# A change to a kernel

A Trainium2 kernel in raw Bass for eight cores. Each change is traced through the code before it is run; then its result is given, and at the end why.

## The inputs

From the reference program:

~~~python
D_MODEL = 2048
BATCH = 2
SEQ = 8192
DEPTH = 1
CHUNK = 64
D_MIX = D_MODEL
CONV_WIDTH = D_MIX // 2
CONV_HEADS = 8
CONV_HEAD_DIM = CONV_WIDTH // CONV_HEADS
CONV_K = 3
POOL_WIDTH = D_MIX - CONV_WIDTH
POOL_WINDOWS = (2, 4, 8, 16)
N_POOL_GROUPS = len(POOL_WINDOWS)
POOL_GROUP_DIM = POOL_WIDTH // N_POOL_GROUPS
IN_PROJ_WIDTH = 3 * CONV_WIDTH + POOL_WIDTH
D_FF = ((8 * D_MODEL // 3 + 255) // 256) * 256
EPS = 1e-6
kernel_name = "hybrid_shortconv_multiscale_pool_block"
def setup_inputs(seed: int = 0) -> dict:
    key = jax.random.key(seed)
    ks = jax.random.split(key, 16)
    L = DEPTH
    def nrm(k, shape, fan_in):
        return jax.random.normal(k, shape, jnp.float32) * (fan_in ** -0.5)
    def gain(k, shape):
        return 1.0 + 0.05 * jax.random.normal(k, shape, jnp.float32)
    return {
        "x": jax.random.normal(ks[0], (BATCH, SEQ, D_MODEL), jnp.float32),
        "ln_mix_pre": gain(ks[1], (L, D_MODEL)),
        "w_in": nrm(ks[2], (L, D_MODEL, IN_PROJ_WIDTH), D_MODEL),
        "conv_w": nrm(ks[3], (L, CONV_K, CONV_WIDTH), CONV_K),
        "pool_w": nrm(ks[4], (L, N_POOL_GROUPS, POOL_GROUP_DIM, POOL_GROUP_DIM), POOL_GROUP_DIM),
        "pool_scale": gain(ks[5], (L, POOL_WIDTH)),
        "w_out": nrm(ks[6], (L, D_MIX, D_MODEL), D_MIX),
        "ln_mix_post": gain(ks[7], (L, D_MODEL)),
        "ln_ffn_pre": gain(ks[8], (L, D_MODEL)),
        "w_gate": nrm(ks[9], (L, D_MODEL, D_FF), D_MODEL),
        "w_up": nrm(ks[10], (L, D_MODEL, D_FF), D_MODEL),
        "w_down": nrm(ks[11], (L, D_FF, D_MODEL), D_FF),
        "ln_ffn_post": gain(ks[12], (L, D_MODEL)),
    }
~~~

## The kernel

This version passes the check below. Parts that the changes do not touch are left out, as marked.

~~~python
import numpy as np
import concourse.bass as bass
import concourse.mybir as mybir
from concourse.bass_utils import run_bass_kernel_spmd
from contextlib import ExitStack
F32 = mybir.dt.float32
BF16 = mybir.dt.bfloat16
AF = mybir.ActivationFunctionType
ALU = mybir.AluOpType
N_CORES = 8
D = 2048
KC = 16
TT = 512
NTILE = 4
TOK = 2048
HALO = 16
DFF = 5632
FC = 44
EPS = 1e-6
NCONST = 160
C_G0, C_G1, C_G2, C_G3, C_CONV, C_PSC, C_INV = 0, 16, 32, 48, 64, 88, 96
STD_P = 3
class Count:
    def __init__(self, sem):
        self.sem, self.n, self.value = sem, 0, {}
    def tick(self, *events):
        self.n += 1
        for ev in events:
            self.value[ev] = self.n
        return 1
    def landed(self, *events):
        self.n += 16
        for ev in events:
            self.value[ev] = self.n
        return 16
    def at(self, *event):
        return self.value[event] if PASS["real"] else 1
    def has(self, *event):
        return event in self.value
PASS = {"real": False}
class Nothing:
    def then_inc(self, sem, n):
        return self
class Queue:
    def __init__(self, engine):
        self.engine, self.past = engine, {}
    def wait_ge(self, sem, value):
        if self.engine is None or self.past.get(sem.name, 0) >= value:
            return
        self.past[sem.name] = value
        self.engine.wait_ge(sem, value)
    def matmul(self, out, **kw):
        return self.engine.matmul(out, **kw) if self.engine is not None else Nothing()
    def activation(self, **kw):
        return self.engine.activation(**kw) if self.engine is not None else Nothing()
    def tensor_tensor(self, **kw):
        return self.engine.tensor_tensor(**kw) if self.engine is not None else Nothing()
    def tensor_scalar(self, **kw):
        return self.engine.tensor_scalar(**kw) if self.engine is not None else Nothing()
    def scalar_tensor_tensor(self, **kw):
        return self.engine.scalar_tensor_tensor(**kw) if self.engine is not None else Nothing()
    def memset(self, ap, value):
        return self.engine.memset(ap, value) if self.engine is not None else Nothing()
    def dma_start(self, **kw):
        return self.engine.dma_start(**kw) if self.engine is not None else Nothing()
class Ring:
    def __init__(self, slots):
        self.slots, self.turn, self.of, self.before, self.holder = list(slots), 0, {}, {}, {}
        self.kept = set()
    def take(self, *key, lo=0, keep=False):
        for _ in range(len(self.slots) + 1):
            if self.turn < lo:
                self.turn = lo
            s = self.slots[self.turn]
            self.turn = (self.turn + 1) % len(self.slots)
            if s not in self.kept:
                break
        else:
            raise RuntimeError("no buffer is free")
        if keep:
            self.kept.add(s)
        self.of[key], self.before[key] = s, self.holder.get(s)
        self.holder[s] = key
        return s
    def give(self, *key):
        self.kept.discard(self.of[key])
    def restart(self):
        self.turn, self.holder, self.kept = 0, {}, set()
def std_plan():
    plan, ns, nx, ng = {}, 0, 0, 0
    for m in range(1, 8 * STD_P + 1):
        st, x1, xg, closed = [], [], [], False
        if m >= 2:
            while ns < KC and 8.6 + 1.45 * ns < 1.73 * m:
                st.append(ns)
                ns += 1
                closed = ns == KC
            while nx < min(KC, ns + 4):
                x1.append(nx)
                nx += 1
            if ns == KC:
                for _ in range(3):
                    if ng < KC:
                        xg.append(ng)
                        ng += 1
        plan[m] = (st, closed, x1, xg)
    assert ns == KC
    return plan, list(range(ng, KC))
STD_PLAN, STD_REST = std_plan()
N_ACC = 3
J0 = 2
SEQ = [(par, j) for par in (0, 1) for j in range(J0)] + [(par, j) for j in range(J0, 8) for par in (0, 1)]
TAIL_PAIRS = [6, 7, 5, 0, 1, 2, 3, 4]
STEP = {pj: s for s, pj in enumerate(SEQ)}
POOLED = [s for s in range(16) if SEQ[s][1] % 2 == 1]
YP_AT = {s: s + 2 if SEQ[s][1] >= J0 or SEQ[s][0] == 1 else s + 1 for s in POOLED}
YP = {n: [s for s in POOLED if YP_AT[s] == n] for n in range(18)}
PST = {n: [s for s in POOLED if YP_AT[s] + 1 == n] for n in range(18)}
GROUPS = [(kind, f) for f in range(STD_P, 22) for kind in ("g", "u")]
NG = len(GROUPS)
NEXT_AT = {n + 14 * t + 1: (t, 2 * n) for t in range(2) for n in range(8)}
CONV_OUT_AT = [3, 4, 5, 7, 8, 9, 11, 12]
N_CONV_GU = 24
STD_F = [list(range(STD_P)), list(range(STD_P - 1, -1, -1))]
HALVES = [[(f, e2) for f in STD_F[par] for e2 in range(2)] for par in range(2)]
def std_unit(p, par, f, z):
    return ("std", p, par if f == 0 else 0, f, z)
# ... lines 128 to 141 left out
    slot, before, before_sums, before_isums, turn, holder = {}, {}, [], [], [0, 1, 2, 3, 4], {}
    for st in stages:
# ... lines 144 to 152 left out
        if st[0] in ("std", "gu"):
# ... lines 154 to 159 left out
STAGES, SLOT, BEFORE, BEFORE_SUMS, BEFORE_ISUMS = unit_stages()
PLACE = {st: n for n, st in enumerate(STAGES)}
def build_program():
    nc = bass.Bass("TRN2", target_bir_lowering=False)
    xt = nc.dram_tensor("xt", [NTILE, 128, KC, TT], F32, kind="ExternalInput").ap()
    xhalo_d = nc.dram_tensor("xhalo_d", [128, KC, HALO], F32, kind="ExternalInput").ap()
    consts_d = nc.dram_tensor("consts", [128, NCONST], F32, kind="ExternalInput").ap()
    w_in_d = nc.dram_tensor("wst_in", [16, 128, 4096], F32, kind="ExternalInput").ap()
    pool_w_d = nc.dram_tensor("pool_w", [4, 256, 256], F32, kind="ExternalInput").ap()
    w_out_d = nc.dram_tensor("wst_out", [8, 128, 4096], F32, kind="ExternalInput").ap()
    w_gu_d = nc.dram_tensor("wst_gu", [44, 128, 4096], F32, kind="ExternalInput").ap()
    w_dn_d = nc.dram_tensor("wst_dn", [8, 128, 11264], F32, kind="ExternalInput").ap()
    yT = nc.dram_tensor("yT", [NTILE, 128, KC, TT], F32, kind="ExternalOutput").ap()
    wo_bf = nc.dram_tensor("wo_bf", [8, 128, 4096], BF16, kind="Internal").ap()
    wd_bf = nc.dram_tensor("wd_bf", [8, 128, 11264], BF16, kind="Internal").ap()
    rsd = nc.dram_tensor("rsd", [2, 128, TT], F32, kind="Internal").ap()
    pool_w_v = pool_w_d.rearrange("g (kc p) j -> p g kc j", p=128)
    with ExitStack() as es:
        def sb(name, shape, dt):
            return es.enter_context(nc.sbuf_tensor(name, shape, dt))
        def count(name):
            return Count(es.enter_context(nc.semaphore(name)))
        XG = sb("XG", [128, 56, TT], BF16)
        F0 = sb("F0", [128, FC, TT], BF16)
        F1 = sb("F1", [128, FC, TT], BF16)
        units = [sb(f"unit{i}", [128, 4096], BF16) for i in range(5)]
        Tt = [sb(f"tt{i}", [128, TT], F32) for i in range(10)]
# ... lines 187 to 194 left out
        banks = [es.enter_context(nc.psum_tensor(f"bank{i}", [128, TT], F32)) for i in range(8)]
        mm, ac, dv = count("mm_done"), count("act_done"), count("vec_done")
        unit_in = [count(f"unit_in{i}") for i in range(5)]
        x_in = [[count(f"x{w}_in{i}") for i in range(8)] for w in range(2)]
# ... lines 199 to 213 left out
        def ps(*key):
            return banks[bank_ring.of[key]]
        def sqv(*key):
            i = sq_ring.of.get(key, 0)
            return Tt[7 + i // 2][:].bitcast(BF16)[:, (i % 2) * TT:(i % 2 + 1) * TT]
        def sc(*key):
            return Tt[sc_ring.of.get(key, 4)]
        def gt(*key):
            return Tt[gt_ring.of.get(key, 0)]
        def cst(c):
            return consts[:, c:c + 1]
        def f32v(ap):
            return ap.bitcast(F32).rearrange("p a b -> p (a b)")
        def xg(par, k):
            return XG[:, 16 * par + k, :]
        def mixed(par, k):
            if par == 0:
                return XG[:, 32 + k, :]
            return XG[:, 48 + k, :] if k < 8 else F0[:, k - 8, :]
        def ffv(par, i):
            if par:
                lo = 2 * i if i < 4 else 2 * i + 4
                return f32v(F0[:, lo:lo + 2, :])
            if i < 12:
                return f32v(XG[:, 32 + 2 * i:34 + 2 * i, :])
            return f32v(XG[:, 2 * i:2 * i + 2, :])
        def ffv2(par, n):
            if par == 0:
                t, lo = XG, 32 + 4 * n if n < 6 else 4 * n
            else:
                t, lo = F0, 4 * n if n < 2 else 4 * n + 4
            return t[:, lo:lo + 4, :].bitcast(F32).rearrange("p (k a) b -> p k (a b)", a=2)
        def xs(k, where=0):
            return f32v(F0[:, 12 + 2 * k:14 + 2 * k, :]) if where == 0 else f32v(XG[:, 16 + 2 * k:18 + 2 * k, :])
        def xs2(n, where=0):
            t = F0[:, 12 + 4 * n:16 + 4 * n, :] if where == 0 else XG[:, 16 + 4 * n:20 + 4 * n, :]
            return t.bitcast(F32).rearrange("p (k a) b -> p k (a b)", a=2)
        def x1v(i):
            return f32v(XG[:, 2 * i:2 * i + 2, :])
        def x1v2(n):
            return XG[:, 4 * n:4 * n + 4, :].bitcast(F32).rearrange("p (k a) b -> p k (a b)", a=2)
        def nxb(i):
            return f32v((F0, F1)[i // 2][:, 40 + 2 * (i % 2):42 + 2 * (i % 2), :])
        def mov(i):
            return f32v(F1[:, 2 * i:2 * i + 2, :])
        def wide(i):
            return f32v(F1[:, 32 + 3 * i:35 + 3 * i, :])[:, 0:528]
        def vbuf(par, j):
            return f32v(F0[:, 24:27, :])[:, 0:528] if par == 1 and j >= J0 else wide(1)
        def PL(i):
            return F1[:, 12 + i, :]
        poolw = F0[:, 8:12, :].rearrange("p a b -> p (a b)").rearrange("p (g k n) -> p g k n", g=4, k=2)
        def ffa(par, f):
            return (F0, F1)[par][:, f, :]
        def unit(st):
            return units[SLOT[st]]
        def unit_at(st):
            return unit_in[SLOT[st]]
        def quad(st, n):
            return unit(st)[:, 1024 * n:1024 * n + 1024]
        def SQ(z, n):
            return units[4][:, (2 * z + n) * 1024:(2 * z + n + 1) * 1024]
        def XB(lo):
            return XG[:, lo:lo + 8, :]
        IT1, IT2, IT3 = F0[:, 36:44, :], F1[:, 20:28, :], F0[:, 28:36, :]
        def IT4(lo, hi):
            if hi <= 4:
                return F1[:, 28 + lo:28 + hi, :]
            t = Tt[lo // 2 - 2][:].bitcast(BF16).rearrange("p (k n) -> p k n", n=TT)
            return t[:, lo % 2:lo % 2 + hi - lo, :]
        def csq(i):
            t = Tt[(3, 6)[(i // 2) % 2]][:].bitcast(BF16)
            return t[:, (i % 2) * TT:(i % 2 + 1) * TT]
        def tensor_program(q):
            def bank(*key, keep=False):
                b = bank_ring.take(*key, keep=keep)
                old = bank_ring.before[key]
                if old is not None and ac.has("bank", *old):
                    q.wait_ge(ac.sem, ac.at("bank", *old))
                if old is not None and dv.has("bank", *old):
                    q.wait_ge(dv.sem, dv.at("bank", *old))
                return banks[b]
            def unit_ready(st):
                q.wait_ge(unit_at(st).sem, unit_at(st).at(*st))
            def ones_mm(out, rhs, first, end):
                return q.matmul(out, lhsT=ones[:], rhs=rhs, start=first, stop=end)
            def first_norm(t):
                b = bank("x_stat", t, keep=True)
                for kc in range(KC):
                    src = ac if kc % 2 == 0 else dv
                    q.wait_ge(src.sem, src.at("x_sq", t, kc))
                    ones_mm(b[:], sqv("x_sq", t, kc), kc == 0, kc == KC - 1).then_inc(
                        mm.sem, mm.tick(("x_stat", t, kc), ("sq", "x_sq", t, kc)))
                bank_ring.give("x_stat", t)
            def in_stage(p):
                def cols(s):
                    j = SEQ[s][1]
                    u0, u1 = ("in", p, j, 0), ("in", p, j, 1)
                    return (("C", u0, 0), ("u", u0, 1), ("v", u1, 0), ("B", u1, 1))
                def wv(st, k, col):
                    o = (2 * col + k // 8) * 1024 + (k % 8) * 128
                    return unit(st)[:, o:o + 128]
                def halos(s, keep=False):
                    b = bank("halo", s, keep=keep)
                    q.wait_ge(dv.sem, dv.at("xgh"))
                    for hi, (name, st, col) in enumerate(cols(s)[:3]):
                        unit_ready(st)
                        for k in range(KC):
                            i = q.matmul(b[:, 16 * hi:16 * hi + HALO], lhsT=wv(st, k, col), rhs=xgh[:, k, :],
                                         start=k == 0, stop=k == KC - 1)
                    i.then_inc(mm.sem, mm.tick(("halo", s)))
                def M(s, part):
                    par, j = SEQ[s]
                    if p == 0 and s == 0:
                        if part == 1:
                            return
                        bs = {c[0]: bank("in", p, s, c[0]) for c in cols(s)}
                        for two in (cols(s)[:2], cols(s)[2:]):
                            unit_ready(two[0][1])
                            for k in range(KC):
                                q.wait_ge(dv.sem, dv.at("xg", p, par, k))
                                for name, st, col in two:
                                    i = q.matmul(bs[name][:], lhsT=wv(st, k, col), rhs=xg(par, k), start=k == 0, stop=k == KC - 1)
                                    if k == KC - 1:
                                        i.then_inc(mm.sem, mm.tick(("in", p, s, name)))
                    else:
                        for name, st, col in cols(s)[2 * part:2 * part + 2]:
                            b = bank("in", p, s, name)
                            unit_ready(st)
                            for k in range(KC):
                                q.wait_ge(dv.sem, dv.at("xg", p, par, k))
                                i = q.matmul(b[:], lhsT=wv(st, k, col), rhs=xg(par, k), start=k == 0, stop=k == KC - 1)
                            done = [("in", p, s, name)]
                            if par == 1 and name == "B":
                                done += [("unit", "in", p, j, 0), ("unit", "in", p, j, 1)]
                            i.then_inc(mm.sem, mm.tick(*done))
                    if p == 0 and par == 0 and part == 0:
                        halos(s)
                def stats(s):
                    for x in PST[s]:
                        pool_stats(p, x)
                    if s >= 1:
                        head_stats(p, s - 1)
                    for x in YP[s]:
                        pool_mm(p, x)
                def plain(s, col):
                    par, j = SEQ[s]
                    name, st, c = cols(s)[col]
                    b = bank("in", p, s, name)
                    unit_ready(st)
                    for k in range(KC):
                        i = q.matmul(b[:], lhsT=wv(st, k, c), rhs=xg(par, k), start=k == 0, stop=k == KC - 1)
                    done = [("in", p, s, name)]
                    if par == 1 and name == "B":
                        done.append(("unit", "in", p, j, 1))
                        if j == 7:
                            done.append(("in_done", p, 1))
                    i.then_inc(mm.sem, mm.tick(*done))
# ... lines 372 to 396 left out
                    q.wait_ge(dv.sem, dv.at("ic22", p, j))
                    product(a, quad(st, 3), lambda k: IT4(k, k + 1)[:, 0, :], False, ("in", p, s, "u"), ("unit", "in", p, j, 0))
                    bank_ring.give("ia", p, j)
                    plain(s, 3)
                    if p == 0:
                        bank_ring.give("halo", s)
                for s in range(16):
                    if SEQ[s][1] >= J0:
                        if SEQ[s][0] == 0:
                            seven(s)
                        else:
                            plain(s, 2)
                            stats(s)
                            plain(s, 3)
                        continue
                    M(s, 0)
                    stats(s)
                    if p == 0 and s == 1:
                        first_norm(1)
                    if p == 1 and s == 0:
                        acc_stats("rs3", 0, 1)
                    M(s, 1)
            def head_stats(p, s):
                par, j = SEQ[s]
                b = bank("hst", p, s)
                q.wait_ge(ac.sem, ac.at("y_sq", p, s))
                ones_mm(b[:], sqv("y_sq", p, s), True, True).then_inc(mm.sem, mm.tick(("hst", p, s), ("sq", "y_sq", p, s)))
            def pool_mm(p, s):
                par, j = SEQ[s]
                g = j // 2
                for e2 in range(2):
                    b = bank("yp", p, s, e2)
                    q.wait_ge(dv.sem, dv.at("pl", p, par, j))
                    q.wait_ge(poolw_in.sem, poolw_in.at("poolw", p))
                    for k in range(2):
                        i = q.matmul(b[:], lhsT=poolw[:, g, k, e2 * 128:(e2 + 1) * 128], rhs=PL(4 * par + (2 * g + k) % 4),
                                     start=k == 0, stop=k == 1)
                    i.then_inc(mm.sem, mm.tick(("yp", p, s, e2)))
            def pool_stats(p, s):
                b = bank("pst", p, s)
                for e2 in range(2):
                    q.wait_ge(ac.sem, ac.at("yp_sq", p, s, e2))
                    ones_mm(b[:], sqv("yp_sq", p, s, e2), e2 == 0, e2 == 1).then_inc(
                        mm.sem, mm.tick(("pst", p, s, e2), ("sq", "yp_sq", p, s, e2)))
            def acc_stats(what, p, par):
                b = bank(what, p, par)
                q.wait_ge(dv.sem, dv.at("acc_out", what, p, par))
                ones_mm(b[:], sqv("acc_out", what, p, par), True, True).then_inc(
                    mm.sem, mm.tick((what, p, par), ("sq", "acc_out", what, p, par)))
            def chain_stat(p, par, i):
                b = bank("cst", p, par, keep=True) if i == 0 else ps("cst", p, par)
                q.wait_ge(ac.sem, ac.at("x1_sq", p, par, i))
                ones_mm(b[:], csq(i), i == 0, i == KC - 1).then_inc(mm.sem, mm.tick(("cst", p, par, i)))
                if i == KC - 1:
                    bank_ring.give("cst", p, par)
            def out_tile(p, par):
                def block(i, lo, hi):
                    st = ("out", p, par, i // 2)
                    b = bank("out", p, par, i, keep=hi < KC) if lo == 0 else ps("out", p, par, i)
                    unit_ready(st)
                    w = unit(st)[:, :].rearrange("p (k n) -> p k n", n=256)
                    for k in range(lo, hi):
                        q.wait_ge(dv.sem, dv.at("mixed", p, par, k))
                        inst = q.matmul(b[:], lhsT=w[:, k, (i % 2) * 128:(i % 2 + 1) * 128], rhs=mixed(par, k),
                                        start=k == 0, stop=k == KC - 1)
                    if hi == KC:
                        bank_ring.give("out", p, par, i)
                        inst.then_inc(mm.sem, mm.tick(("out", p, par, i), ("unit", *st)))
# ... lines 465 to 485 left out
            def std_tile(p, par):
                m = 0
                for f in STD_F[par]:
                    for e2 in range(2):
                        for z in range(2):
# ... lines 491 to 493 left out
                            for h in range(2):
# ... lines 495 to 500 left out
                                if par == 0:
# ... lines 502 to 504 left out
                                    for x in STD_PLAN[m][0]:
                                        chain_stat(p, 1, x)
            def product(b, lhs, rhs, first, *done):
                for k in range(8):
                    i = q.matmul(b[:], lhsT=lhs[:, k * 128:(k + 1) * 128], rhs=rhs(k),
                                 start=first and k == 0, stop=k == 7, skip_group_check=not first)
                i.then_inc(mm.sem, mm.tick(*done))
            def xgk(lo):
                return lambda k: XG[:, lo + k, :]
            def gu_fast(p):
                for n in range(NG + 1):
# ... lines 516 to 542 left out
                    if p == 0 and n - 3 in NEXT_AT and NEXT_AT[n - 3][1] == KC - 2:
                        t = NEXT_AT[n - 3][0]
                        b = bank("nx_stat", t)
                        q.wait_ge(dv.sem, dv.at("nx_acc", t))
                        ones_mm(b[:], sqv("nx_acc", t), True, True).then_inc(mm.sem, mm.tick(("nx_stat", t), ("sq", "nx_acc", t)))
            def dn_tile(p, par):
                for c in range(8):
# ... lines 550 to 583 left out
        def scalar_program(q):
            def act(func, out, in_, *done, scale=1.0, bias=0.0):
                if func == AF.Copy:
                    return q.activation(out=out, in_=in_, func=func).then_inc(ac.sem, ac.tick(*done))
                return q.activation(out=out, in_=in_, func=func, scale=scale, bias=bias).then_inc(ac.sem, ac.tick(*done))
            def rsqrt(bank_key, n, out, *done):
                cols = out.shape[1]
                act(AF.Ln, out, ps(*bank_key)[:, 0:cols], ("bank", *bank_key), scale=1.0 / n, bias=EPS)
                q.wait_ge(ac.sem, ac.n)
                act(AF.Exp, out, out, *done, scale=-0.5)
            def sq_take(*key, lo=0):
                sq_ring.take(*key, lo=lo)
                old = sq_ring.before[key]
                if old is not None:
                    src = mm if mm.has("sq", *old) else dv
                    q.wait_ge(src.sem, src.at("sq", *old))
                return sqv(*key)
            def sc_take(*key):
                sc_ring.take(*key)
                old = sc_ring.before[key]
                if old is not None:
                    q.wait_ge(dv.sem, dv.at("sc", *old))
                return sc(*key)
            def gt_take(*key):
                gt_ring.take(*key)
                old = gt_ring.before[key]
                if old is not None:
                    q.wait_ge(dv.sem, dv.at("gt", *old))
                return gt(*key)
            def first_norm(t):
                for kc in range(KC):
                    if kc % 2 == 0:
                        out = sq_take("x_sq", t, kc)
                        q.wait_ge(x_in[0][kc // 2].sem, x_in[0][kc // 2].at("x", t, kc // 2))
                        act(AF.Square, out, xs(kc), ("x_sq", t, kc))
                    else:
                        sq_ring.take("x_sq", t, kc)
                q.wait_ge(mm.sem, mm.at("x_stat", t, KC - 1))
                rsqrt(("x_stat", t), D, Tt[t][:], ("x_rs", t))
            def heads(p, s):
                out = sc_take("head", p, s)
                q.wait_ge(mm.sem, mm.at("hst", p, s))
                rsqrt(("hst", p, s), 128, out[:], ("head", p, s))
            def pool_evac(p, s):
                for e2 in range(2):
                    q.wait_ge(mm.sem, mm.at("yp", p, s, e2))
                    if s > POOLED[0]:
                        q.wait_ge(dv.sem, dv.at("pool", p, POOLED[POOLED.index(s) - 1], e2))
                    act(AF.Copy, mov(4 + e2), ps("yp", p, s, e2)[:], ("yp", p, s, e2))
                    out = sq_take("yp_sq", p, s, e2)
                    act(AF.Square, out, ps("yp", p, s, e2)[:], ("yp_sq", p, s, e2), ("bank", "yp", p, s, e2))
            def pools(p, s):
                out = sc_take("pool", p, s)
                q.wait_ge(mm.sem, mm.at("pst", p, s, 1))
                rsqrt(("pst", p, s), 256, out[:], ("pool_rs", p, s))
            def in_stage(p):
                def folds(s):
                    par, j = SEQ[s]
                    if j >= J0 and par == 0:
                        q.wait_ge(mm.sem, mm.at("iP1", p, j))
                        q.wait_ge(dv.sem, dv.at("cu", p, s - 1))
                        act(AF.Copy, mov(0), ps("ia", p, j)[:], ("is1", p, j))
                        q.wait_ge(mm.sem, mm.at("iP5", p, j))
                        act(AF.Copy, Tt[9][:], ps("ib", p, j)[:], ("is5", p, j))
                        q.wait_ge(mm.sem, mm.at("iP6", p, j))
                        act(AF.Copy, Tt[6][:], ps("ia", p, j)[:], ("ih2", p, j))
# ... lines 650 to 673 left out
                def E1(s):
# ... lines 675 to 679 left out
                    elif s >= 1:
                        q.wait_ge(dv.sem, dv.at("pl", p, *SEQ[3 if s > 3 else s - 1]))
                    if p == 1 and s == 2 * J0 + 1:
                        q.wait_ge(y_out[5].sem, y_out[5].at("y", 0, 1, 5))
# ... lines 684 to 698 left out
                def y_square(s):
                    out = sq_take("y_sq", p, s)
                    q.wait_ge(dv.sem, dv.at("y", p, s))
                    act(AF.Square, out, mov(2 + s % 2), ("y_sq", p, s))
                if p == 1:
                    q.wait_ge(dv.sem, dv.at("xg", 1, 1, KC - 1))
                for s in range(16):
                    if p == 0 and s == 1:
# ... lines 707 to 721 left out
            def acc_rsqrt(what, p, par, out):
                q.wait_ge(mm.sem, mm.at(what, p, par))
                rsqrt((what, p, par), D, out[:], (what, p, par))
            def evac(what, p, par, i, out):
                key = (what, p, par, i)
                q.wait_ge(mm.sem, mm.at(*key))
                if i == 0:
                    act(AF.Square, Tt[2][:], ps(*key)[:], ("e_sq", *key))
                else:
                    sq = sq_take("e_sq", *key)
                    act(AF.Square, sq, ps(*key)[:], ("e_sq", *key))
                act(AF.Copy, out, ps(*key)[:], ("e", *key), ("bank", *key))
                if i == KC - 1:
                    sq_ring.take("acc_out", {"out": "rs1", "dn": "rs3"}[what], p, par)
# ... lines 736 to 750 left out
            def chain_sq(p, par, i):
                if i >= 4:
                    q.wait_ge(mm.sem, mm.at("cst", p, par, i - 4))
                q.wait_ge(dv.sem, dv.at("x1", p, par, i))
                act(AF.Square, csq(i), xs(i, par), ("x1_sq", p, par, i))
            def chain_rsqrt(p, par):
                q.wait_ge(mm.sem, mm.at("cst", p, par, KC - 1))
                rsqrt(("cst", p, par), D, Tt[1][:], ("rs2", p, par))
# ... lines 759 to 778 left out
                def silu(n):
                    f, e2 = HALVES[par][n]
                    if n >= 2:
                        f0, e0 = HALVES[par][n - 2]
                        q.wait_ge(dv.sem, dv.at("ff", p, par, 2 * f0 + e0))
                    elif par == 1:
                        q.wait_ge(dv.sem, dv.at("ff", p, 0, 4 + n))
                    q.wait_ge(mm.sem, mm.at("std", p, par, f, e2, 0))
                    act(AF.Silu, Tt[(4, 9)[n % 2]][:], ps("std", p, par, f, e2, 0)[:], ("silu", p, par, n),
                        ("bank", "std", p, par, f, e2, 0))
# ... lines 789 to 804 left out
                def fin(n, bank_key, idx):
                    if GROUPS[n][0] == "g":
                        act(AF.Silu, gt_take("gsilu", p, n, idx)[:], ps(*bank_key)[:], ("gsilu", p, n, idx), ("bank", *bank_key))
# ... lines 808 to 846 left out
            def evac_dn(p, par, i):
                if i == 0:
                    if par == 0:
                        q.wait_ge(dv.sem, dv.at("ff", p, 0, FC - 1))
                        q.wait_ge(rs_io[1].sem, rs_io[1].at("rs_out", 1))
                    else:
                        q.wait_ge(dv.sem, dv.at("acc_out", "rs3", p, 0))
                evac("dn", p, par, i, ffv(par, i))
            def dn_tile(p, par):
                for c in range(8):
                    if par == 1 and c == 0:
                        acc_rsqrt("rs3", p, 0, Tt[3])
                    if c >= 1:
                        evac_dn(p, par, 2 * c - 2)
                        evac_dn(p, par, 2 * c - 1)
                evac_dn(p, par, 14)
                evac_dn(p, par, 15)
# ... lines 864 to 878 left out
            acc_rsqrt("rs3", 1, 1, Tt[3])
        def vector_program(q):
            def tt(out, in0, in1, op, *done):
                return q.tensor_tensor(out=out, in0=in0, in1=in1, op=op).then_inc(dv.sem, dv.tick(*done))
            def stt(out, in0, scalar, in1, op1, *done):
                return q.scalar_tensor_tensor(out=out, in0=in0, scalar=scalar, in1=in1, op0=ALU.mult, op1=op1).then_inc(
                    dv.sem, dv.tick(*done))
            def own():
                q.wait_ge(dv.sem, dv.n)
            def first_norm(t):
                for kc in range(1, KC, 2):
                    old = sq_ring.before.get(("x_sq", t, kc))
                    if old is not None:
                        src = mm if mm.has("sq", *old) else ac
                        q.wait_ge(src.sem, src.at("sq", *old))
                    q.wait_ge(x_in[0][kc // 2].sem, x_in[0][kc // 2].at("x", t, kc // 2))
                    tt(sqv("x_sq", t, kc), xs(kc), xs(kc), ALU.mult, ("x_sq", t, kc))
                q.wait_ge(ac.sem, ac.at("x_rs", t))
                for kc in range(KC):
                    stt(xg(t, kc), xs(kc), cst(C_G0 + kc), Tt[t][:], ALU.mult, ("xg", 0, t, kc))
            def heads(p, s):
                par, j = SEQ[s]
                q.wait_ge(ac.sem, ac.at("head", p, s))
                q.wait_ge(dv.sem, dv.at("y", p, s))
                tt(mixed(par, j), mov(2 + s % 2), sc("head", p, s)[:], ALU.mult, ("mixed", p, par, j), ("sc", "head", p, s))
            def pools(p, s):
                par, j = SEQ[s]
                q.wait_ge(ac.sem, ac.at("pool_rs", p, s))
                for e2 in range(2):
                    c = j - 1 + e2
                    if p == 1 and par == 1 and c < 8:
                        q.wait_ge(y_out[c // 4].sem, y_out[c // 4].at("y", 0, 1, c // 4))
                    stt(mixed(par, 8 + c), mov(4 + e2), cst(C_PSC + c), sc("pool", p, s)[:], ALU.mult,
                        ("mixed", p, par, 8 + c), ("pool", p, s, e2), ("sc", "pool", p, s))
            def window_sums(p, s):
# ... lines 914 to 942 left out
            def in_stage(p):
                cu, pp = wide(0), mov(1)
                def E0(s):
# ... lines 946 to 958 left out
                    if s >= 1 and 2 * p + SEQ[s - 1][0] < NTILE - 1:
                        q.wait_ge(ac.sem, ac.at("carry_cu", 2 * p + SEQ[s - 1][0], SEQ[s - 1][1]))
                    if s >= 1:
                        q.wait_ge(dv.sem, dv.at("pp", p, s - 1))
# ... lines 963 to 967 left out
                    own()
                    q.tensor_scalar(out=pp, in0=cu[:, 2:2 + TT], scalar1=cst(C_CONV + 16 + j), scalar2=None, op0=ALU.mult).then_inc(
                        dv.sem, dv.tick(("pp0", p, s)))
                    if t > 0:
# ... lines 972 to 976 left out
                def gate(s):
                    q.wait_ge(mm.sem, mm.at("in", p, s, "B"))
                    if s >= 2:
                        q.wait_ge(ac.sem, ac.at("y_sq", p, s - 2))
                    q.wait_ge(dv.sem, dv.at("pp", p, s))
                    if s >= 2:
                        q.wait_ge(dv.sem, dv.at("mixed", p, *SEQ[s - 2]))
                    tt(mov(2 + s % 2), pp, ps("in", p, s, "B")[:], ALU.mult, ("y", p, s), ("bank", "in", p, s, "B"))
                    if SEQ[s][1] < J0:
                        window_sums(p, s)
                def sums_a(j):
                    st, z = ("in", p, j, 0), j % 2
                    q.wait_ge(unit_at(st).sem, unit_at(st).at(*st))
                    if j >= J0 + 2:
                        q.wait_ge(mm.sem, mm.at("iP6", p, j - 2))
                    tt(SQ(z, 0), quad(st, 2), quad(st, 3), ALU.add, ("iS1", p, j))
                    own()
                    tt(SQ(z, 1), SQ(z, 0), quad(st, 0), ALU.subtract, ("iS2", p, j))
# ... lines 995 to 1019 left out
                        q.wait_ge(dv.sem, dv.at("xg", p, 1, KC - 1))
# ... lines 1021 to 1073 left out
            def chain_scale(p, par, i):
                stt(mov(i), mov(i), cst(C_G1 + i), Tt[0][:], ALU.mult, ("ms", p, par, i))
            def chain_start(p, par):
                q.wait_ge(ac.sem, ac.at("rs1", p, par))
                q.wait_ge(ac.sem, ac.at("e", "out", p, par, 0))
                chain_scale(p, par, 0)
            def chain_x1(p, par, i):
                if i + 1 < KC:
                    q.wait_ge(ac.sem, ac.at("e", "out", p, par, i + 1))
                    chain_scale(p, par, i + 1)
                q.wait_ge(x_in[par][i // 2].sem, x_in[par][i // 2].at("x", 2 * p + par, i // 2, "r"))
                q.wait_ge(dv.sem, dv.at("ms", p, par, i))
                tt(xs(i, par), mov(i), xs(i, par), ALU.add, ("x1", p, par, i))
            def chain_xf(p, par, i):
                q.wait_ge(ac.sem, ac.at("rs2", p, par))
                if par == 1:
                    q.wait_ge(x1_out[1][i // 4].sem, x1_out[1][i // 4].at("x1", p, 1, i // 4))
                q.wait_ge(dv.sem, dv.at("x1", p, par, i))
                if par == 1 and i >= 1:
                    q.wait_ge(dv.sem, dv.at("xf", p, 1, i // 2))
                stt(xg(par, i), xs(i, par), cst(C_G2 + i), Tt[1][:], ALU.mult, ("xf", p, par, i))
# ... lines 1095 to 1114 left out
                def gated(n):
                    f, e2 = HALVES[par][n]
                    q.wait_ge(mm.sem, mm.at("std", p, par, f, e2, 1))
                    q.wait_ge(ac.sem, ac.at("silu", p, par, n))
                    tt(ffa(par, 2 * f + e2), ps("std", p, par, f, e2, 1)[:], Tt[(4, 9)[n % 2]][:], ALU.mult,
                       ("ff", p, par, 2 * f + e2), ("std_end", p, par), ("bank", "std", p, par, f, e2, 1))
# ... lines 1121 to 1147 left out
                def sums_a(n):
                    st, z = ("gu", p, n), n % 2
                    q.wait_ge(unit_at(st).sem, unit_at(st).at(*st))
                    if n >= 2:
                        q.wait_ge(mm.sem, mm.at("P6", p, n - 2))
                    tt(SQ(z, 0), quad(st, 2), quad(st, 3), ALU.add, ("S1", p, n))
                    own()
                    tt(SQ(z, 1), SQ(z, 0), quad(st, 0), ALU.subtract, ("S2", p, n))
                    tt(quad(st, 2), quad(st, 0), quad(st, 2), ALU.subtract, ("S3", p, n))
                def sums_b(n):
                    st = ("gu", p, n)
                    q.wait_ge(mm.sem, mm.at("P1", p, n))
                    q.wait_ge(dv.sem, dv.at("S3", p, n))
                    tt(quad(st, 0), quad(st, 1), SQ(n % 2, 1), ALU.subtract, ("S4", p, n))
                def fin(n, bank_key, idx, par, f):
                    if GROUPS[n][0] == "u":
                        q.wait_ge(ac.sem, ac.at("gsilu", p, n - 1, idx))
                        tt(ffa(par, f), ps(*bank_key)[:], gt("gsilu", p, n - 1, idx)[:], ALU.mult, ("ff", p, par, f),
                           ("bank", *bank_key), ("gt", "gsilu", p, n - 1, idx))
# ... lines 1167 to 1215 left out
            def tail_start(p, par):
                q.wait_ge(ac.sem, ac.at("rs3", p, par))
            def tail_scale(p, par, i):
                q.wait_ge(ac.sem, ac.at("e", "dn", p, par, i))
                stt(ffv(par, i), ffv(par, i), cst(C_G3 + i), Tt[3][:], ALU.mult, ("fs", p, par, i))
            def tail_add(i):
                q.wait_ge(dv.sem, dv.at("fs", 1, 1, i))
                q.wait_ge(x1_back[i // 2].sem, x1_back[i // 2].at("x1", i // 2))
                tt(x1v(i), ffv(1, i), x1v(i), ALU.add, ("y", i))
            def next_x(t, n, i):
                q.wait_ge(chunk_in[i].sem, chunk_in[i].at("op", t, n))
                q.wait_ge(rs_io[t].sem, rs_io[t].at("rs_in", t))
                stt(xg(t, n), Tt[i][:], cst(C_G0 + n), Tt[t][:], ALU.mult, ("xg", 1, t, n))
# ... lines 1229 to 1269 left out
        def gpsimd_program(q):
            state = {"load": 0, "conv": 0}
            def load(st):
# ... lines 1273 to 1283 left out
                    src = w_in_d[2 * st[2] + st[3]]
                elif st[0] == "out":
                    src = wo_bf[st[3]]
                    q.wait_ge(CONV_OF("wo", st[3]).sem, CONV_OF("wo", st[3]).at("wo", st[3]))
                elif st[0] == "std":
                    src = w_gu_d[2 * st[3] + st[4]]
                elif st[0] == "gu":
                    src = w_gu_d[2 * STD_P + st[2]]
                else:
                    size = 4096 if st[4] < 2 else 3072
                    src = wd_bf[st[3]][:, st[4] * 4096:st[4] * 4096 + size]
                    for i in range(4):
                        q.wait_ge(CONV_OF("wd", st[3], i).sem, CONV_OF("wd", st[3], i).at("wd", st[3], i))
                if PLACE[st] == 0:
                    q.wait_ge(x_in[0][4].sem, x_in[0][4].at("x", 0, 4))
                elif PLACE[st] < 4:
                    q.wait_ge(x_in[0][6].sem, x_in[0][6].at("x", 0, 6))
                b = 2048 if size == 4096 else 1024
                q.dma_start(out=unit(st)[:, 0:size].rearrange("p (a b) -> p a b", b=b),
                            in_=src.rearrange("p (a b) -> p a b", b=b)).then_inc(unit_in[s].sem, unit_in[s].landed(st))
            def done(*used):
                for st in used:
                    gone.add(st)
                while state["load"] < len(STAGES):
                    st = STAGES[state["load"]]
                    if BEFORE[st] is not None and BEFORE[st] not in gone:
                        return
                    load(st)
                    state["load"] += 1
            def convert(dst, src, *key):
                c = conv[state["conv"] % 4]
                conv_at[key] = state["conv"] % 4
                state["conv"] += 1
                if c.n:
                    q.wait_ge(c.sem, c.n)
                q.dma_start(out=dst, in_=src).then_inc(c.sem, c.landed(key))
            def CONV_OF(*key):
                return conv[conv_at.get(key, 0)]
            def load_pw(p):
                if p == 1:
                    q.wait_ge(mm.sem, mm.at("dn", 0, 0, KC - 1))
                q.dma_start(out=poolw, in_=pool_w_v).then_inc(poolw_in.sem, poolw_in.landed(("poolw", p)))
            def conv_out(u):
                convert(wo_bf[u].rearrange("p (a b) -> p a b", b=2048), w_out_d[u].rearrange("p (a b) -> p a b", b=2048), "wo", u)
            def conv_dn(u):
                c, i = divmod(u, 4)
                convert(wd_bf[c][:, i * 2816:(i + 1) * 2816].rearrange("p (a b) -> p a b", b=1408),
                        w_dn_d[c][:, i * 2816:(i + 1) * 2816].rearrange("p (a b) -> p a b", b=1408), "wd", c, i)
            def add_y(p, par, n):
                q.wait_ge(x1_out[par][n].sem, x1_out[par][n].at("x1", p, par, n))
                q.wait_ge(dv.sem, dv.at("fs", p, par, 2 * n + 1))
                q.dma_start(out=yT[2 * p + par][:, 2 * n:2 * n + 2, :], in_=ffv2(par, n), accum_op=ALU.add).then_inc(
                    y_out[n].sem, y_out[n].landed(("y", p, par, n)))
# ... lines 1337 to 1379 left out
        def sync_program(q):
            def load_x(t, n, where, *ev):
                c = x_in[where][n]
                q.dma_start(out=xs2(n, where), in_=xt[t][:, 2 * n:2 * n + 2, :]).then_inc(c.sem, c.landed(ev))
            def store_x1(p, par, n):
                q.wait_ge(dv.sem, dv.at("x1", p, par, 2 * n + 1))
                c = x1_out[par][n]
                q.dma_start(out=yT[2 * p + par][:, 2 * n:2 * n + 2, :], in_=xs2(n, par)).then_inc(c.sem, c.landed(("x1", p, par, n)))
            def reload_x1(n):
                q.wait_ge(x1_out[1][n].sem, x1_out[1][n].at("x1", 1, 1, n))
                c = x1_back[n]
                q.dma_start(out=x1v2(n), in_=yT[3][:, 2 * n:2 * n + 2, :]).then_inc(c.sem, c.landed(("x1", n)))
            def store_y(n):
                q.wait_ge(dv.sem, dv.at("y", 2 * n + 1))
                q.dma_start(out=yT[3][:, 2 * n:2 * n + 2, :], in_=x1v2(n)).then_inc(y_end[n].sem, y_end[n].landed(("y", n)))
            def load_chunk(t, kc, i, *ev):
                q.dma_start(out=Tt[i][:], in_=xt[t][:, kc, :]).then_inc(chunk_in[i].sem, chunk_in[i].landed(ev))
            q.dma_start(out=consts[:], in_=consts_d).then_inc(consts_in.sem, consts_in.landed(("consts",)))
            q.dma_start(out=xhalo[:], in_=xhalo_d).then_inc(halo_in.sem, halo_in.landed(("halo",)))
            for n in range(8):
                load_x(0, n, 0, "x", 0, n)
            for n in range(8):
                q.wait_ge(dv.sem, dv.at("xg", 0, 0, 2 * n + 1))
                load_x(1, n, 0, "x", 1, n)
            for p in range(2):
                if p == 0:
                    for n in range(3):
                        q.wait_ge(dv.sem, dv.at("xg", 0, 1, 2 * n + 1))
                        load_x(0, n, 0, "x", 0, n, "r")
                else:
                    for n in range(3):
                        q.wait_ge(y_out[n + 2].sem, y_out[n + 2].at("y", 0, 1, n + 2))
                        load_x(2, n, 0, "x", 2, n, "r")
                q.wait_ge(mm.sem, mm.at("in_done", p, 1))
                for n in (4, 5, 6, 7, 3):
                    if n == 3:
                        q.wait_ge(dv.sem, dv.at("pl", p, 1, 7))
                        if p == 0:
                            q.wait_ge(ac.sem, ac.at("carry_v", 1, 7))
# ... lines 1419 to 1428 left out
                if p == 0:
                    q.wait_ge(x1_out[0][7].sem, x1_out[0][7].at("x1", 0, 0, 7))
                    q.wait_ge(dv.sem, dv.at("xf", 0, 0, KC - 1))
                    for n in range(32):
                        if n >= 4:
                            q.wait_ge(ac.sem, ac.at("nx_sq", *divmod(n - 4, KC)))
                        if n == KC:
                            q.wait_ge(ac.sem, ac.at("nx_rs", 0))
                            q.dma_start(out=rsd[0], in_=Tt[7][:]).then_inc(rs_io[0].sem, rs_io[0].landed(("rs_out", 0)))
                        c = next_in[n % 4]
                        q.dma_start(out=nxb(n % 4), in_=xt[2 + n // KC][:, n % KC, :]).then_inc(
                            c.sem, c.landed(("nx", n // KC, n % KC)))
                    q.wait_ge(ac.sem, ac.at("nx_rs", 1))
                    q.dma_start(out=rsd[1], in_=Tt[7][:]).then_inc(rs_io[1].sem, rs_io[1].landed(("rs_out", 1)))
                    q.wait_ge(dv.sem, dv.at("ff", 0, 0, FC - 1))
                    for t in range(2):
                        q.wait_ge(rs_io[t].sem, rs_io[t].at("rs_out", t))
                        q.dma_start(out=Tt[t][:], in_=rsd[t]).then_inc(rs_io[t].sem, rs_io[t].landed(("rs_in", t)))
                    for n in range(KC):
                        if n >= 2:
                            q.wait_ge(dv.sem, dv.at("xg", 1, 0, n - 2))
                        load_chunk(2, n, (6, 9)[n % 2], "op", 0, n)
                if p == 1:
# ... lines 1452 to 1456 left out
                if p == 0:
                    for n in range(KC):
                        q.wait_ge(dv.sem, dv.at("xg", 1, 1, n - 4) if n >= 4 else dv.at("xg", 1, 0, KC - 1))
                        load_chunk(3, n, (4, 5, 6, 9)[n % 4], "op", 1, n)
            for n in range(N_ACC, 8):
# ... lines 1462 to 1480 left out
        def _(e):
            sync_program(Queue(e))
        @block.gpsimd
        def _(e):
            gpsimd_program(Queue(e))
        @block.tensor
        def _(e):
            tensor_program(Queue(e))
        @block.scalar
        def _(e):
            scalar_program(Queue(e))
        @block.vector
        def _(e):
            vector_program(Queue(e))
    return nc
_PROGRAM = None
def _host_layout(x, ln_mix_pre, w_in, conv_w, pool_w, pool_scale, w_out, ln_mix_post,
# ... lines 1498 to 1506 left out
    def stage_major(w, ncol):
        K, N = w.shape
        return np.ascontiguousarray(
            w.reshape(K // 128, 128, N // ncol, ncol).transpose(2, 1, 0, 3).reshape(N // ncol, 128, (K // 128) * ncol))
# ... lines 1511 to 1517 left out
    def pk(v):
        return np.asarray(v, f32).reshape(-1, 128).T
# ... lines 1520 to 1531 left out
        xt = np.ascontiguousarray(
            x[b, q * TOK:(q + 1) * TOK, :].reshape(NTILE, TT, KC, 128).transpose(0, 3, 2, 1))
# ... lines 1534 to 1536 left out
        cst = base.copy()
# ... lines 1538 to 1544 left out
def kernel(x, ln_mix_pre, w_in, conv_w, pool_w, pool_scale, w_out, ln_mix_post,
# ... lines 1546 to 1549 left out
    if _PROGRAM is None:
        _PROGRAM = build_program()
# ... lines 1552 to 1559 left out
~~~

## The check

Each version is built for the chip and then run in the instruction-level simulator with its race detector on. The run must end, and the outputs must be finite and agree with the reference within bounds. A version can fail by a data race, a semaphore race, a deadlock, NaN or inf, wrong values, a read of memory that it has not written, or a refusal by the build. The simulator fills memory that was never written with NaN and refuses most reads of bytes that still belong to an earlier tile. The race detector takes semaphore waits and drains, with what follows from them, as order. Queue order serves between TensorE's matmuls and transposes, except in the row-tile case below; on another engine it does not order a compute instruction's write after an earlier compute instruction's read, whatever the distance. It also counts as data races, when nothing orders them, two engines on one PSUM bank and 32-partition quadrant, reads included; two matmuls from different row tiles of one tiling mode into one bank and quadrant; and two Pool instructions in which different Q7 cores both read or both write the same 16 partitions, the cores being counted from each operand's start partition. A wait on an engine's compute instruction covers its earlier compute instructions. Most reads of SBUF or PSUM bytes last written under another tensor's name are refused, padding included.

## Change 1, to the kernel above

~~~diff
--- before.py
+++ after.py
@@ -109,7 +109,7 @@
 STD_PLAN, STD_REST = std_plan()
 N_ACC = 3
 J0 = 2
-SEQ = [(par, j) for par in (0, 1) for j in range(J0)] + [(par, j) for j in range(J0, 8) for par in (0, 1)]
+SEQ = [(par, j) for j in range(8) for par in (0, 1)]
 TAIL_PAIRS = [6, 7, 5, 0, 1, 2, 3, 4]
 STEP = {pj: s for s, pj in enumerate(SEQ)}
 POOLED = [s for s in range(16) if SEQ[s][1] % 2 == 1]
@@ -248,6 +248,12 @@
         def xs2(n, where=0):
             t = F0[:, 12 + 4 * n:16 + 4 * n, :] if where == 0 else XG[:, 16 + 4 * n:20 + 4 * n, :]
             return t.bitcast(F32).rearrange("p (k a) b -> p k (a b)", a=2)
+        def xo(n, blocks):
+            lo = 2 * n
+            t = XG[:, 36 + lo:36 + lo + 2 * blocks, :] if n < 10 else F1[:, lo:lo + 2 * blocks, :]
+            return t.bitcast(F32).rearrange("p (k a) b -> p k (a b)", a=2)
+        def x0(t, k):
+            return xs(k) if t == 0 else xo(k, 1)[:, 0, :]
         def x1v(i):
             return f32v(XG[:, 2 * i:2 * i + 2, :])
         def x1v2(n):
@@ -409,10 +415,10 @@
                             stats(s)
                             plain(s, 3)
                         continue
+                    if p == 0 and s == 1:
+                        first_norm(1)
                     M(s, 0)
                     stats(s)
-                    if p == 0 and s == 1:
-                        first_norm(1)
                     if p == 1 and s == 0:
                         acc_stats("rs3", 0, 1)
                     M(s, 1)
@@ -615,7 +621,7 @@
                     if kc % 2 == 0:
                         out = sq_take("x_sq", t, kc)
                         q.wait_ge(x_in[0][kc // 2].sem, x_in[0][kc // 2].at("x", t, kc // 2))
-                        act(AF.Square, out, xs(kc), ("x_sq", t, kc))
+                        act(AF.Square, out, x0(t, kc), ("x_sq", t, kc))
                     else:
                         sq_ring.take("x_sq", t, kc)
                 q.wait_ge(mm.sem, mm.at("x_stat", t, KC - 1))
@@ -892,10 +898,10 @@
                         src = mm if mm.has("sq", *old) else ac
                         q.wait_ge(src.sem, src.at("sq", *old))
                     q.wait_ge(x_in[0][kc // 2].sem, x_in[0][kc // 2].at("x", t, kc // 2))
-                    tt(sqv("x_sq", t, kc), xs(kc), xs(kc), ALU.mult, ("x_sq", t, kc))
+                    tt(sqv("x_sq", t, kc), x0(t, kc), x0(t, kc), ALU.mult, ("x_sq", t, kc))
                 q.wait_ge(ac.sem, ac.at("x_rs", t))
                 for kc in range(KC):
-                    stt(xg(t, kc), xs(kc), cst(C_G0 + kc), Tt[t][:], ALU.mult, ("xg", 0, t, kc))
+                    stt(xg(t, kc), x0(t, kc), cst(C_G0 + kc), Tt[t][:], ALU.mult, ("xg", 0, t, kc))
             def heads(p, s):
                 par, j = SEQ[s]
                 q.wait_ge(ac.sem, ac.at("head", p, s))
@@ -1296,8 +1302,10 @@
                         q.wait_ge(CONV_OF("wd", st[3], i).sem, CONV_OF("wd", st[3], i).at("wd", st[3], i))
                 if PLACE[st] == 0:
                     q.wait_ge(x_in[0][4].sem, x_in[0][4].at("x", 0, 4))
+                elif PLACE[st] == 1:
+                    q.wait_ge(x_in[0][6].sem, x_in[0][6].at("x", 0, 6))
                 elif PLACE[st] < 4:
-                    q.wait_ge(x_in[0][6].sem, x_in[0][6].at("x", 0, 6))
+                    q.wait_ge(x_in[0][5].sem, x_in[0][5].at("x", 1, 5))
                 b = 2048 if size == 4096 else 1024
                 q.dma_start(out=unit(st)[:, 0:size].rearrange("p (a b) -> p a b", b=b),
                             in_=src.rearrange("p (a b) -> p a b", b=b)).then_inc(unit_in[s].sem, unit_in[s].landed(st))
@@ -1398,9 +1406,11 @@
             q.dma_start(out=xhalo[:], in_=xhalo_d).then_inc(halo_in.sem, halo_in.landed(("halo",)))
             for n in range(8):
                 load_x(0, n, 0, "x", 0, n)
+            first = ("in", 0, 0, 0)
+            q.wait_ge(unit_at(first).sem, unit_at(first).at(*first))
             for n in range(8):
-                q.wait_ge(dv.sem, dv.at("xg", 0, 0, 2 * n + 1))
-                load_x(1, n, 0, "x", 1, n)
+                q.dma_start(out=xo(2 * n, 2), in_=xt[1][:, 2 * n:2 * n + 2, :]).then_inc(
+                    x_in[0][n].sem, x_in[0][n].landed(("x", 1, n)))
             for p in range(2):
                 if p == 0:
                     for n in range(3):
~~~

### Trace

1. Hunks in order.
 - `SEQ` becomes (0,0),(1,0),(0,1),(1,1),(0,2)…; it feeds STEP, POOLED, YP and PST.
 - `xo` and `x0` are new: XG[36:56] for n below 10, F1[20:32] above, each viewed as F32.
 - Tensor: `first_norm(1)` moves ahead of `M(1, 0)` and `stats(1)`.
 - Scalar and vector `first_norm` read `x0(t, kc)`.
 - Gpsimd: PLACE 1 waits for x(0,6); PLACE 2 and 3 wait for `("x", 1, 5)` on x_in[0][5].
 - Sync: the second eight loads no longer wait on `("xg", 0, 0, 2n+1)`. One wait on the first unit's semaphore replaces the eight, and the data goes to `xo`.

2. Shapes of `xo`. For n=0, blocks=2, it is XG[36:40], four rows of 512 BF16, viewed as two F32 blocks of 512. For n=8 it is XG[52:56], the end of the 56 rows. For n=10 it is F1[20:24]; for n=14, F1[28:32]. `x0(1,15)` is F1[30:32], inside what the n=14 load writes. All rows read are written by the eight loads under the same tensor names.

3. Is anything live in those rows? At the start XG[36:56] and F1[20:32] have no printed earlier user. Later users include `mixed(0,4..)` from XG[36], `mixed(1,0)` = XG[48], IT2 and IT4. The first overlapping one in XG, `mixed(1,0)`, needs hst(0,1), so it needs `M(1,…)`, whose matmuls wait `dv.at("xg", 0, 1, k)` for all k. The vector reads have therefore completed, and the scalar ones precede `x_rs`. The F0 reload with "r" waits on xg(0,1,2n+1), after all of tile 0's reads. These close.

4. New SEQ indices. POOLED becomes 2,3,6,7,10,11,14,15. YP_AT(2)=3 and YP_AT(3)=5; PST is 4 and 6. The last, s=15, gives YP 17 and PST 18, while the old order also ended at s=15 with 17. PST(18) is not in range(18) in either version, and the tail call for it lies in left-out lines. `SEQ[3]` is (1,1) before and after, and s=5 is still (1,2), so the `2 * J0 + 1` test keeps its meaning. `M` now takes its halo banks at s=0 and s=2; with eight banks in the ring the old holders belong to earlier steps. Nothing fails in the printed lines here.

5. Gpsimd and sync pacing: can they wait on each other? Sync issues eight tile-0 loads, then waits for `("in", 0, 0, 0)`. If that unit is PLACE 0 (the stage list is partly left out), gpsimd loads it after x(0,4), which is already issued. PLACE 1 waits for x(0,6), also issued. PLACE 2 waits for x(1,5), which is issued once the first unit lands. No cycle arises here.

6. Semaphore counts. `Count.landed` adds 16. For n=0, x(0,0) is value 16 on x_in[0][0] and x(1,0) is value 32. Scalar waits 16 before `act(AF.Square, out, x0(0,0), …)`; vector waits 16 before the kc=1 product. In the old code the DMA for x(1,0) followed `dv.at("xg", 0, 0, 1)`. That event needs `x_rs`, which needs all squares, so every wait for 16 had been passed before the second DMA could start.

7. What orders x(1,n) after x(0,n) now? Sync has waited only for the first unit's 16. That unit's DMA follows gpsimd's wait for `("x", 0, 4)`, so the chain covers x_in[0][4]'s completion. For n=5,6,7 nothing on sync has seen 16. Could issue on one queue stand in? The Trainium skill's DMA page says completion is not FIFO per issuing engine, and that when two DMAs in flight share one semaphore the later one's engine increments can fill the earlier one's count. So x_in[0][7] can reach 16 from a mixture of x(0,7) and x(1,7) while part of F0[40:44] is still stale.

8. Does the wait by a consumer close it? Scalar's and vector's waits for 16 on x_in[0][n] are not ordered before the x(1,n) issue by any line; even for n=4 only gpsimd's wait precedes it. Gpsimd's PLACE 1 wait on x_in[0][6] ≥ 16 stands in the same position: PLACE 0 may already have landed and x(1,6) may already be incrementing. The waits can be met by different increments. This is a finding on three semaphores, at the very start.

9. Does the moved tensor `first_norm(1)` also stall? In the old order `stats(1)` ran `head_stats(p, 0)`, which waits `ac.at("y_sq", 0, 0)`, before `first_norm(1)`. Scalar's `first_norm(1)` ends by waiting for x_stat(1,15). Since that version completes, scalar's `y_square(0)` must come before its `first_norm(1)` call. The call lines are left out, and no hunk edits them.

10. With that order kept, y_sq(0) holds one square slot. `sqv` addresses Tt[7 + i // 2] of ten tiles, so there are at most six slots, and 16 takes of x_sq(1,·) reach that slot. The taker then waits for `("sq", "y_sq", 0, 0)`, ticked by `head_stats(0)`, which now sits on TensorE behind the sixteen statistics of `first_norm(1)`. That is a circular wait if no left-out line reorders scalar by SEQ. It is a strong second suspicion, met later, at step s=1.

11. Weighing. The riskiest change is the removal of the eight waits that separated two increments on each x_in[0][n]. It rests entirely on printed lines and is met while tile 0 is still being normed. The circular wait over the square slots would follow, though it leans on left-out scalar calls. The forecast is that the run is reported first for a semaphore race on x_in[0], with a deadlock as the next most likely outcome.

Verdict before the run: it fails with a semaphore race (chance of passing: 4 in 100).

### Result

The version failed with a semaphore race.

~~~text
SemaphoreRace: SP (I-62) increments semaphore 113:x0_in5 from 16 to 32 and is not ordered after Activation (I-13594)'s wait for it >= 16, which can be met by SP (I-53) (incremented it to 16) and also by this update: on hardware the wait may pass after either.
~~~

## Trying a fix

Steps 7 and 8 found it: SP I-62 is the x(1,5) load, I-53 the x(0,5) load, both on x0_in5, and Activation I-13594 waits for 16. SP must await each first load itself. Step 10's circular wait is mended too, with stats(1) ahead of first_norm(1).

~~~diff
--- before.py
+++ after.py
@@ -417,7 +417,9 @@
                         continue
                     if p == 0 and s == 1:
+                        stats(s)
                         first_norm(1)
                     M(s, 0)
-                    stats(s)
+                    if p == 1 or s != 1:
+                        stats(s)
                     if p == 1 and s == 0:
                         acc_stats("rs3", 0, 1)
@@ -1410,4 +1412,5 @@
             q.wait_ge(unit_at(first).sem, unit_at(first).at(*first))
             for n in range(8):
+                q.wait_ge(x_in[0][n].sem, x_in[0][n].at("x", 0, n))
                 q.dma_start(out=xo(2 * n, 2), in_=xt[1][:, 2 * n:2 * n + 2, :]).then_inc(
                     x_in[0][n].sem, x_in[0][n].landed(("x", 1, n)))
~~~

Each increment from 16 to 32 now follows the increments that every wait for 16 counted, which is enough for all eight semaphores. At s = 1, stats holds only head_stats(0, 0), whose inputs come from step 0, so the square slot is freed before the sixteen statistics. The remaining risk is the left-out scalar and vector order under the new SEQ, where step 1 now needs xg of tile 1, and hidden reuse of the xo rows. Chance of passing: 66 in 100.

The patched version passed the check.

The pass confirms that, with both hunks in, no race or deadlock is left; the patched version was not run on a chip, and neither hunk was tried alone. The SP waits cure the fault. They give up having tile 1's load of a pair in flight before tile 0's has landed. "SP must await each first load itself" is too strong: separate semaphores, `x_in[1][n]` with its waits moved too, should by the same rule also do.

## Why change 1 failed

A wait for at least a count is safe from an increment that it did not count when that increment is ordered after the wait, or after the increments that the wait counted. The message shows that neither held. The Trainium skill's DMA page backs this for trn2: two DMAs in flight on one semaphore can pass a wait early, with partitions still stale. A chip could be harmed too if x(0, 5) still lags; not run.

Before the change `q.wait_ge(dv.sem, dv.at("xg", 0, 0, 2 * n + 1))` gave the order: that event follows `x_rs` of tile 0, and so the squares with their waits and the increments that those counted.

The trace in hindsight. Step 7, with step 8, decided it: nothing after the removed waits orders x(1, n) behind scalar's and vector's waits for 16.

A false claim. Step 6, "every wait for 16 had been passed": the squares order only scalar's and vector's waits; for gpsimd's waits on `x_in[0][4]` and `x_in[0][6]` the printed lines show no such order. Those waits were safe all the same, since x(1, 4) and x(1, 6) came after the increments that they counted.

Steps 4, 5, 9 and 10 lean partly on left-out lines. The circular wait of steps 9 and 10 was not run, since the race ended the first run and the patched version already had `stats(1)` ahead of `first_norm(1)`. Its arithmetic holds: at most six square slots, 16 takes, and `head_stats(0)` behind them. The pass fits that reading and does not prove it.

To carry over. When a change removes a wait so that a second DMA can start earlier, check whether it raises the same semaphore as the first and whether, for each wait for the lower count on each engine, that DMA's issue is still ordered after the wait or after the increments that the wait counted.
